# A change to a kernel

A Trainium2 kernel in raw Bass. Each change is traced through the code before it is run; then its result is given, and at the end why.

## The inputs

From the reference program:

~~~python
D_MODEL = 1024
BATCH = 1
SEQ = 512
DEPTH = 2
CHUNK = 64
Q_BLOCK = 128
RMS_EPS = 1e-6
ROPE_THETA = 500000.0
MLA_ROPE_THETA = 10000.0
MACARON_WEIGHT = 0.5
N_MOD = 9
D_FF = 2816
FOX_HEADS = 8
FOX_HD = 64
FOX_GATE_BIAS = 3.0
DSA_HEADS = 8
DSA_HD = 64
DSA_ROT = DSA_HD // 4
IDX_HEADS = 4
IDX_HD = 64
IDX_ROT = IDX_HD // 4
DSA_TOPK_MAX = 256
MLA_HEADS = 8
MLA_NOPE = 128
MLA_ROPE = 64
MLA_V = 128
MLA_Q_LORA = 384
MLA_KV_LORA = 256
MLA_DOWN = MLA_Q_LORA + MLA_KV_LORA + MLA_ROPE
HYB_SIZES = (FOX_HEADS * FOX_HD, FOX_HEADS * FOX_HD, FOX_HEADS * FOX_HD, FOX_HEADS,
             DSA_HEADS * DSA_HD, DSA_HEADS * DSA_HD, DSA_HEADS * DSA_HD,
             IDX_HEADS * IDX_HD, IDX_HEADS, IDX_HD)
HYB_IN = sum(HYB_SIZES)
HYB_OUT = FOX_HEADS * FOX_HD + DSA_HEADS * DSA_HD
N_EVEN = (DEPTH + 1) // 2
N_ODD = DEPTH // 2
D_FF_2 = 4 * D_MODEL
EPS = 1e-6
NEG_BIG = -1e30
M_HEADS = 4
M_DIM = D_MODEL // 16
M_WIDTH = M_HEADS * M_DIM
M_CONV = 4
M_CHUNK = 128
def setup_inputs(seed=0):
    out = dict(first_inputs(seed))
    for name, value in second_inputs(seed + 1).items():
        if name != "x":
            out[name + "_2"] = value
    return out
def setup_inputs(seed=0):
    import zlib
    import numpy as np
    out = dict(_drawn_inputs(seed))
    spreads = {}
    factors = {'norm_g': 5.083,
     'fox_b_f': 3.504,
     'mla_q_norm': 8.0,
     'mla_kv_norm': 8.0,
     'mlstm_norm_g_2': 8.0,
     'diff_q_norm_g_2': 7.515,
     'diff_k_norm_g_2': 7.57,
     'diff_subln_g_2': 4.37,
     'hgrn_lb_param_2': 3.283,
     'hgrn_norm_g_2': 8.0}
    for name, (base, spread) in spreads.items():
        noise = np.random.default_rng([zlib.crc32(name.encode()), seed]).standard_normal(out[name].shape)
        drawn = base * np.exp(spread * noise) if base else spread * noise
        out[name] = __import__('jax').numpy.asarray(drawn.astype(out[name].dtype))
    for name, factor in factors.items():
        out[name] = (out[name] * factor).astype(out[name].dtype)
    return out
~~~

## The kernel

This version passes the check below. Parts that the changes do not touch are left out, as marked.

~~~python
import math
from contextlib import ExitStack
import numpy as np
import concourse.bass as bass
from concourse import mybir
F32 = mybir.dt.float32
F32R = mybir.dt.float32r
I32 = mybir.dt.int32
U32 = mybir.dt.uint32
ALU = mybir.AluOpType
ACT = mybir.ActivationFunctionType
AX = mybir.AxisListType
P = 128
T = 512
NB = T // P
D = 1024
DC = D // P
FF = 2816
FC = FF // P
# ... lines 20 to 24 left out
NEG = -1e30
LOWEST = -3e38
RMS_EPS = 1e-6
FOX_H = 8
DSA_H = 8
IDX_H = 4
MLA_H = 8
# ... lines 32 to 41 stand in the diff
    for name, width in table:
        off[name] = (n, width)
        n += width
    return off, n
COFF, NCONST = _offsets(CONSTS)
COFF2, NCONST2 = _offsets(CONSTS2)
SMALL = [("norm_g", DEPTH * 3 * DC), ("final_g", DC), ("norm1", DEPTH * DC), ("norm2", DEPTH * DC),
# ... lines 49 to 51 left out
SOFF, NSMALL = _offsets(SMALL)
def slab_loop(eng, n, body, chains=(), unroll=RING, peel=None):
# ... lines 54 to 66 left out
        for ch, _ in chains:
# ... lines 68 to 71 left out
class Chain:
    def __init__(self, eng, sem):
        self.eng, self.sem, self.n = eng, sem, 0
        self.it, self.per, self.base = None, 0, 0
# ... lines 76 to 80 left out
        self.it = None
    def __call__(self, ins):
        self.n += 1
        ins.then_inc(self.sem, 1)
        self.eng.wait_ge(self.sem, self.n if self.it is None else self.it * self.per + self.n)
class Place:
    def __init__(self, eng, sems):
        self.eng, self.sems = eng, sems
        self.slab = self.group = self.ada = 0
        self.cut = 0
        self.low = 0
        self.norm = self.sq = self.silu = self.tu = self.ur = 0
        self.rope = self.unit = self.prob = self.head = 0
        self.seen = {}
    def got(self, name, n=1):
        self.seen[name] = self.seen.get(name, 0) + n
        self.eng.wait_ge(self.sems(name), self.seen[name])
    def passed(self, name, n=1):
        self.seen[name] = self.seen.get(name, 0) + n
    def groups_taken(self):
        if self.group:
            self.eng.wait_ge(self.sems("lin_taken0"), (self.group + 1) // 2)
        if self.group > 1:
            self.eng.wait_ge(self.sems("lin_taken1"), self.group // 2)
    def chunk_final(self, c, per):
        g = self.group - DC // per + c // per
        if self.group:
            self.eng.wait_ge(self.sems(f"lin_taken{g % 2}"), g // 2 + 1)
def at(value, it, per):
    return value if isinstance(it, int) else it * per + value
# ... lines 111 to 113 left out
def build(nc, x, small, consts, consts2, pos, adab, w, out):
    with ExitStack() as ctx:
        sems = {}
        def s(name):
            if name not in sems:
                sems[name] = ctx.enter_context(nc.semaphore(name))
            return sems[name]
# ... lines 121 to 126 left out
        def over(name, shape, base, chunk=0):
# ... lines 128 to 130 left out
        big = sb("big", [P, 32, T])
        wk = sb("wk", [P, 6, T])
        tabs = sb("tabs", [P, 4, T])
        ring = sb("ring", [P, RING, SLAB])
        S = sb("S", [P, 2, T])
        E = sb("E", [P, 4, T])
        ET = sb("ET", [P, 2, T])
        ada_in = sb("ada_in", [P, 2, DC * 256])
        ada_acc = sb("ada_acc", [P, 256])
        cst = sb("cst", [P, NCONST])
        sm = sb("sm", [P, NSMALL])
        mod = sb("mod", [P, N_ADA * 2])
        modb = sb("modb", [P, N_ADA * 2])
        gain = sb("gain", [P, DC])
# ... lines 145 to 151 left out
        csil = sb("csil", [P, DC])
        tokw = sb("tokw", [P, 4 * NB])
        u_lo = over("u_lo", [P, DC, T], "u")
        u_hi1 = over("u_hi1", [P, DC, T], "big", 28)
# ... lines 156 to 159 left out
        posi = big[:, 24, :].bitcast(I32)
# ... lines 161 to 163 left out
        LP = [ctx.enter_context(nc.psum_tensor(f"LP{i}", [P, 2, T], F32)) for i in range(2)]
        XB = [ctx.enter_context(nc.psum_tensor(f"XB{i}", [P, T], F32)) for i in range(4)]
        LPF = [t[:, :, :].rearrange("p a b -> p (a b)") for t in LP]
        rts, rstds = [rt[:, :], cst2[:, NCONST2:NCONST2 + T]], [rstd[:, :], cst2[:, NCONST2 + T:NCONST2 + 2 * T]]
        def cc(name, a=0, n=None):
            t, (o, wd) = (cst, COFF[name]) if name in COFF else (cst2, COFF2[name])
            return t[:, o + a:o + (wd if n is None else a + n)]
        def gate_row(rows, i):
            return tmpf[rows, i * T:(i + 1) * T] if i < 4 else tabs[rows, i - 2, :]
        def ones_row(rows, n=T):
            return cc("ones", 0, 1)[rows, :].to_broadcast([rows.stop - rows.start, n])
        def sp_(name, a=0, n=1):
            return sm[:, SOFF[name][0] + a:SOFF[name][0] + a + n]
        def blk(b):
            return slice(b * P, (b + 1) * P)
        def half(i):
            return slice(64 * (i % 2), 64 * (i % 2) + 64)
        def vals(c0, width):
            n = NB * width // T
            return big[:, c0:c0 + n, :].rearrange("p a b -> p (a b)").rearrange("p (t c) -> p t c", c=width)
# ... lines 184 to 195 stand in the diff
        for l in range(DEPTH):
            ORDER += [(f"in{l}", 11, DC * 256, 0, 1), (f"inv{l}", 4, DC * 256, 0, 1), (f"wo{l}", 4, DC * 256, 0, 0)]
            for part in "ab":
                ORDER += [(f"up{l}{part}", 8, DC * 256, 0, 1), (f"down{l}{part}", DC, 16 * P, 0, 1)]
        WIDTH = {name: (n, width, ada) for name, n, width, ada, _ in ORDER}
        CUT = {name for name, _, _, _, two in ORDER if two}
        CUT_SLABS, slabs = [], 0
        for name, n, width, _, two in ORDER:
            CUT_SLABS += [(slabs + k, width) for k in range(n if two else 0)]
# ... lines 205 to 235 stand in the diff
                if name == consts2_at:
                    sp.wait_ge(s("ada_summed"), N_ADA)
                    sp.dma_start(cst2[:, 0:NCONST2], consts2).then_inc(s("const2_in"), 16)
                def load(k, it):
# ... lines 240 to 252 stand in the diff
                pl.slab += n
                pl.ada += n_ada
            sp.wait_ge(s("lin_taken0"), GROUPS // 2 + GROUPS % 2)
            sp.wait_ge(s("lin_taken1"), GROUPS // 2)
            sp.dma_start(out, h[:, :, :]).then_inc(s("out_stored"), 16)
            sp.wait_ge(s("out_stored"), 16)
        @block.tensor
        def _(pe):
            pl = Place(pe, s)
            def mm(o, lhsT, rhs, start=True, stop=True):
                return pe.matmul(o, lhsT=lhsT, rhs=rhs, start=start, stop=stop)
            def ada_sum(a, it):
                pe.wait_ge(s("ada_summed"), at(a + 1, it, RING))
# ... lines 266 to 268 left out
            def linear(name, kind, src, after=None):
                n, width, _ = WIDTH[name]
# ... lines 271 to 277 left out
                def body(k, it):
                    slab, group = pl.slab + k, pl.group + k
                    slot, p = slab % RING, group % 2
                    if group >= 2:
                        pe.wait_ge(s(f"lin_taken{p}"), at(group // 2, it, RING // 2))
                    if cut:
                        pe.wait_ge(s("w_cut"), at(pl.cut + k + 1, it, RING))
                        high, rest = w_hi[:, (pl.cut + k) % 2, 0:width], w_lo[:, slot, 0:width]
                    else:
                        pe.wait_ge(s(f"w_in{slot}"), at(16 * (slab // RING + 1), it, 16))
# ... lines 288 to 315 left out
            def square_sum(n, weights):
                if pl.norm:
                    pe.wait_ge(s("rt_ready"), pl.norm)
# ... lines 319 to 324 left out
            def square_sums(n, weights):
                for i in range(n) if isinstance(n, int) else n:
                    pe.wait_ge(s("rt_ready"), pl.norm - (i > 0))
                    pe.wait_ge(s("sq_ready"), pl.sq + 1)
                    mm(XB[i % 2][:, :], weights, sq[:, i % 2, :]).then_inc(s("sq_used"), 1)
                    pl.sq += 1
                    pl.norm += 1
            def total_sum():
                if pl.norm:
                    pe.wait_ge(s("rt_ready"), pl.norm)
                pl.got("squares_summed")
                mm(XB[0][:, :], cc("ones"), sqa, stop=False)
# ... lines 337 to 344 stand in the diff
                def src(c):
                    if c not in used:
                        used.add(c)
                        pe.wait_ge(s("u_ready"), first + c + 1)
                    return high[:, c, :], u_lo[:, c, :]
                return src
            def hidden_src(n, per=1):
                first, high, low = pl.low, big_r[:, 0:n, :], big_r[:, n:2 * n, :]
                pl.low += n // per
                used = set()
                def src(c):
                    if c // per not in used:
                        used.add(c // per)
                        pe.wait_ge(s("h_cut"), first + c // per + 1)
# ... lines 359 to 365 stand in the diff
                if up == "gu10":
                    ada_sum(N_ADA - 1, 0)
                linear(down + "b", "down", hidden_src(FC // 2))
            def rotate(chunks, weights, ready=None):
                for i, c in enumerate(chunks):
                    if ready:
# ... lines 372 to 374 left out
                    mm(XB[1 + (pl.rope + i) % 2][:, :], weights, big[:, c, :]).then_inc(s("rot_done"), 1)
                pl.rope += len(chunks)
            def attention(heads, score, val, hd, maps=1):
# ... lines 378 to 383 left out
                for n in range(n_units + 3):
                    if n < n_units:
                        hh, qb = divmod(n, NB)
                        for m in range(maps):
# ... lines 388 to 390 left out
                            score(hh, m, qb, XB[k % 2]).then_inc(s("scores_done"), 1)
                    if 0 <= n - 2 < n_units:
# ... lines 393 to 397 left out
                        src = wk[:, 4 + k % 2, :] if maps == 2 else E[:, k % 4, :]
# ... lines 399 to 401 left out
                    if n >= 3:
# ... lines 403 to 406 left out
                            pe.wait_ge(s("o_taken"), g - 1)
                        pe.wait_ge(s("pt_done"), k + 1)
                        o = LP[0][half(hh) if per == 2 else slice(0, P), g % 2, blk(qb)]
                        for b in range(qb + 1):
                            last = mm(o, val(hh, b), ET[:, k % 2, blk(b)], start=b == 0, stop=b == qb)
                        last.then_inc(s("pv_done"), 1)
# ... lines 413 to 432 stand in the diff
            linear("hybv", "tm", src)
            rotate(list(range(DQ, DQ + 8)) + [IQ, IQ + 1, IK], cc("rot16"))
            for b in range(NB):
                last = mm(XB[3][:, 4 * b:4 * b + 4], big[32:36, GT, blk(b)], cc("ident")[32:36, 32:36])
            last.then_inc(s("iw_raw"), 1)
            def fox_score(hh, _, qb, bank):
                W = (qb + 1) * P
                r, o = half(hh), bank[:, 0:(qb + 1) * P]
                mm(o, big[r, FQ + hh // 2, blk(qb)], big[r, FK + hh // 2, 0:W], stop=False)
                one = cc("ident")[0:8, hh:hh + 1]
                mm(o, gate_row(slice(0, 8), 3)[:, blk(qb)], one.to_broadcast([8, W]), start=False, stop=False)
# ... lines 444 to 472 left out
            def mla_score(hh, _, qb, bank):
                W = (qb + 1) * P
# ... lines 475 to 483 left out
            for l in range(DEPTH):
                src = norm(u_hi2)
# ... lines 486 to 488 left out
                pe.wait_ge(s("rt_ready"), pl.norm)
# ... lines 490 to 495 left out
                pe.wait_ge(s("rt_ready"), pl.norm)
# ... lines 497 to 525 left out
                for cp in range(2):
                    if cp:
                        pl.got("em_taken")
                    mm(XB[3][:, :], cc("sel4", cp * P, P)[0:4, :], gate_row(slice(0, 4), 1)).then_inc(s("em_ready"), 1)
# ... lines 530 to 567 left out
                src = norm(u_hi2)
# ... lines 569 to 572 left out
        def _(act):
            pl = Place(act, s)
            def f(o, i, fn, **kw):
                return act.activation(o, i, fn, **kw)
            def rms(srcs, size):
                for c, src in enumerate(srcs):
                    if pl.sq + c >= 2:
                        act.wait_ge(s("sq_used"), pl.sq + c - 1)
                    f(sq[:, c % 2, :], src, ACT.Square).then_inc(s("sq_ready"), 1)
                pl.sq += len(srcs)
                act.wait_ge(s("sq_used"), pl.sq)
                if pl.norm:
                    act.wait_ge(s("rstd_ready"), pl.norm)
                f(rt[:, :], XB[0][:, :], ACT.Sqrt, scale=1.0 / size, bias=cc("eps")).then_inc(s("rt_ready"), 1)
                pl.norm += 1
            def square_one(i, src):
                if pl.sq >= 2:
                    act.wait_ge(s("sq_used"), pl.sq - 1)
                f(sq[:, i % 2, :], src, ACT.Square).then_inc(s("sq_ready"), 1)
                pl.sq += 1
            def root_one(i, used, size):
                act.wait_ge(s("sq_used"), used)
                act.wait_ge(s("rstd_ready"), pl.norm - (i > 0))
# ... lines 596 to 605 left out
            def high(q, it=0):
                slab, width = CUT_SLABS[q]
                slot = slab % RING
                act.wait_ge(s(f"w_in{slot}"), at(16 * (slab // RING + 1), it, 16))
                if q >= 2:
                    act.wait_ge(s("lin_done"), at(CUT_SLABS[q - 2][0] + 1, it, RING))
                f(w_hi[:, q % 2, 0:width], ring[:, slot, 0:width], ACT.Copy).then_inc(s("w_high"), 1)
# ... lines 613 to 627 left out
            def high_input(dst, shift=None):
                for c in range(DC + 1):
# ... lines 630 to 634 left out
                    if c:
                        if shift is not None:
                            pl.got("u_shifted")
                        f(dst[:, c - 1, :], u[:, c - 1, :], ACT.Copy).then_inc(s("u_high"), 1)
                pl.tu += DC
            def hrms(per=1, cut_at=(7,), normed=False):
# ... lines 641 to 655 left out
                if pl.norm:
                    act.wait_ge(s("rstd_ready"), pl.norm)
                f(rt[:, :], XB[0][:, :], ACT.Sqrt, scale=1.0 / D, bias=cc("eps")).then_inc(s("rt_ready"), 1)
# ... lines 659 to 663 left out
            def ffn(l, j, up, down, per=1):
                cut_at = (4, 6) if per == 2 else (7,)
                hrms(per, cut_at)
                high_input(u_hi1, (l * N_MOD + 3 * j) * DC)
                for q in range(len(cut_at), 2):
                    high(pl.cut + q)
                for part in "ab":
                    g0, s0 = pl.group, pl.slab
                    def silu(k, it):
                        act.wait_ge(s("lin_done"), at(s0 + k + 1, it, RING))
                        p = (g0 + k) % 2
# ... lines 675 to 686 stand in the diff
                for n in range(n_units + 2):
                    if n < n_units:
                        W = (n % NB + 1) * P
                        for m in range(maps):
                            k = u0 + n * maps + m
                            act.wait_ge(s("smax_done"), k + 1)
                            if maps == 2:
                                if p0 + n >= 2:
                                    act.wait_ge(s("probs_done"), p0 + n - 1)
                            elif p0 + n >= 4:
# ... lines 697 to 699 left out
                              accum_out=stat[:, k % 4, 1:2]).then_inc(s("exp_done"), 1)
                    if n >= 2:
                        k = p0 + n - 2
                        W = ((n - 2) % NB + 1) * P
                        act.wait_ge(s("transposed"), k + 1)
                        if k >= 2:
                            act.wait_ge(s("pv_done"), k - 1)
# ... lines 707 to 717 stand in the diff
            high_input(u_hi1, (3 * 1) * DC)
            high(pl.cut + 1)
            layer("hyb")
            layer("hybv", last=True)
            def log_sigmoid_parts(row):
                pl.got("gate_abs")
# ... lines 724 to 728 left out
            for n in range(3 * IDX_H):
# ... lines 730 to 732 left out
                W = (n // IDX_H + 2) * P
                f(S[:, n % 2, 0:W], XB[n % 2][:, 0:W], ACT.Relu, scale=0.125).then_inc(s("idx_relu"), 1)
# ... lines 735 to 754 left out
            for l in range(DEPTH):
# ... lines 756 to 797 left out
                for cp in range(2):
                    f(big[:, HQ + cp, :], big[:, HQ + cp, :], ACT.Silu)
                    f(big[:, HG + cp, :], big[:, HG + cp, :], ACT.Silu)
                    f(wk[:, 4, :], big[:, HF + cp, :], ACT.Sigmoid, scale=-1.0).then_inc(s("scalar_chain"), 1)
# ... lines 802 to 805 left out
                    for step in range(1, 10):
# ... lines 807 to 809 left out
                        f(S[:, step % 2, :], wk[:, step % 2, :], ACT.Exp).then_inc(s("ex_ready"), 1)
# ... lines 811 to 815 left out
                for part in "ab":
                    g0, s0, low0 = pl.group, pl.slab, pl.low
                    pl.low += 8
                    def relu(k, it):
                        act.wait_ge(s("lin_done"), at(s0 + k + 1, it, RING))
                        act.wait_ge(s("h_cut"), at(low0 + k - 1, it, RING))
# ... lines 822 to 826 left out
        def _(gp):
            pl = Place(gp, s)
            def rest(q, it=0):
                slab, width = CUT_SLABS[q]
                gp.wait_ge(s("w_high"), at(q + 1, it, RING))
                gp.tensor_tensor(w_lo[:, slab % RING, 0:width], ring[:, slab % RING, 0:width],
                                 w_hi[:, q % 2, 0:width].bitcast(F32), ALU.subtract).then_inc(s("w_cut"), 1)
# ... lines 834 to 849 left out
            def low_hidden(n, per):
                g0, first = pl.group, pl.low
                pl.low += n // per
                def take(k, it):
                    p = (g0 + k) % 2
                    gp.wait_ge(s("h_high"), at(first + k + 1, it, RING))
# ... lines 856 to 858 left out
                    src = tmp[:, p, (2 - per) * T:2 * T].rearrange("p (a b) -> p a b", a=per)
# ... lines 860 to 862 left out
            def squares(cut_at=(7,)):
                h0 = pl.seen.get("h_squared", 0)
                for c in range(1, DC):
                    if c == DC - 1:
                        gp.nop().then_inc(s("squares_summed"), 1)
# ... lines 868 to 872 left out
                    gp.wait_ge(s("h_squared"), h0 + c + 1)
                    gp.tensor_tensor(sqa, sqa, sq[:, c % 2, :], ALU.add).then_inc(s("sq_added"), 1)
# ... lines 875 to 886 left out
            def ffn(up, down, cut_at=(7,)):
                first_input(u_hi1, cut_at)
                for part in "ab":
                    layer(up + part, low_hidden(FC // 2, 1))
                    layer(down + part, last=part == "b")
            def turn(chunks, t):
                for i, c in enumerate(chunks):
                    k = pl.rope + i
                    if k >= 2:
                        gp.wait_ge(s("rope_done"), k - 1)
# ... lines 897 to 903 stand in the diff
            layer("hybv", last=True)
            turn(list(range(DQ, DQ + 8)) + [IQ, IQ + 1, IK], tabs[:, 1, :])
            skip("hybo")
            ffn("gu01", "dn01", (4, 6))
            ffn("gu10", "dn10")
            first_input(u_hi1)
            layer("mlad", last=True)
            skip("mlaq", "mlak", "mlav", "mlao")
            turn([KR] + list(range(QR, QR + 4)), tabs[:, 3, :])
            ffn("gu11", "dn11", (4, 6))
            gp.wait_ge(s("const2_in"), 16)
            squares()
            for l in range(DEPTH):
# ... lines 917 to 922 left out
                for cp in range(2):
                    pl.got("h_kb")
                    for step in range(10):
                        k = (l * 2 + cp) * 10 + step
                        if step == 0:
                            gp.nop().then_inc(s("z_ready"), 1)
# ... lines 929 to 931 left out
                        if k >= 2:
                            gp.wait_ge(s("level_mm"), 2 * (k - 1))
# ... lines 934 to 940 left out
                for part in "ab":
                    layer(f"up{l}{part}", low_hidden(16, 2))
                    layer(f"down{l}{part}", last=part == "b")
        @block.vector
        def _(dve):
            pl = Place(dve, s)
            link = Chain(dve, s("vector_chain"))
            tt, ts, stt = dve.tensor_tensor, dve.tensor_scalar, dve.scalar_tensor_tensor
            def ada_acc_(a, it):
# ... lines 950 to 961 stand in the diff
            def ada_take(a, it):
                dve.wait_ge(s("ada_col"), at(a + 1 - UP0, it, RING))
                if isinstance(it, int):
                    o, b = mod[:, 2 * a:2 * a + 2], modb[:, 2 * a:2 * a + 2]
                else:
                    o, b = (t[:, bass.ds(it * 2 * RING + 2 * a, 2)] for t in (mod, modb))
                tt(o, XB[3][:, 0:2], b, ALU.add).then_inc(s("ada_done"), 1)
            def take(name, body):
                n = WIDTH[name][0]
                n_ada = beside(pl, name)
                def one(k, it):
                    dve.wait_ge(s("lin_done"), at(pl.slab + k + 1, it, RING))
                    body(k, it, (pl.group + k) % 2)
                    if n_ada == n or k < n_ada:
                        ada_take(UP0 + pl.ada + k, it)
                        a = UP0 + 1 + pl.ada + k
                        if a < N_ADA or not isinstance(it, int):
                            ada_acc_(a, it)
                slab_loop(dve, n, one, chains=[(link, DC - 1)] if n_ada == n else (),
                          peel=4 if pl.slab == 0 else n_ada if 0 < n_ada < n else None)
                pl.slab += n
                pl.group += n
                pl.ada += n_ada
            def dyn(t, k, it, step, n):
                a = step * k
                return slice(a, a + n) if isinstance(it, int) else bass.ds(it * step * RING + a, n)
            def root(i=0):
                dve.wait_ge(s("rt_ready"), pl.norm + 1)
# ... lines 990 to 997 stand in the diff
                pl.tu += DC
            def mod_vec(l, j):
                return mod[:, (l * N_MOD + j) * DC:(l * N_MOD + j + 1) * DC]
            def ada_ready(n):
                dve.wait_ge(s("ada_done"), n)
            def mod_in(l, j):
# ... lines 1004 to 1010 stand in the diff
            def cut_hidden(k, it, p, first, per, product):
                if first + k >= 2:
                    dve.wait_ge(s("h_cut"), at(first + k - 1, it, RING))
                o = tmp[:, p, (2 - per) * T:2 * T].rearrange("p (a b) -> p a b", a=per)
                product(o).then_inc(s(f"lin_taken{p}"), 1)
                dve.wait_ge(s(f"lin_taken{p}"), at((pl.group + k) // 2 + 1, it, RING // 2))
                ts(big_r[:, dyn(big, k, it, per, per), :], o, 1.0, None, ALU.mult).then_inc(s("h_high"), 1)
            def hidden(k, it, p):
                dve.wait_ge(s("silu_done"), at(pl.silu + k + 1, it, RING))
                cut_hidden(k, it, p, pl.low, 1, lambda o:
                           tt(o, tmp[:, p, 0:T].unsqueeze(1), LP[p][:, 1:2, :], ALU.mult))
            def position_table(i):
                C1 = 6.28125
                C2 = float(np.float32(2 * math.pi - C1).view(np.int32) & ~0xfff and
                           (np.array(2 * math.pi - C1, np.float32).view(np.int32) & np.int32(~0xfff)).view(np.float32))
# ... lines 1026 to 1045 stand in the diff
                lb = sp_("lb", 0, 4)
                link(tt(st[:, 16:18], lb[:, 0:2], lb[:, 2:4], ALU.max))
                for l in range(DEPTH):
                    ins = tt(st[:, 18 + 2 * l:20 + 2 * l], lb[:, 2 * l:2 * l + 2], st[:, 16:18], ALU.subtract)
                ins.then_inc(s("lb_shifted"), 1)
                pl.got("lb_exp")
                link(tt(st[:, 26:28], st[:, 22:24], st[:, 24:26], ALU.add))
                link(dve.reciprocal(st[:, 28:30], st[:, 26:28]))
                for l in range(DEPTH):
                    link(tt(st[:, 30 + 2 * l:32 + 2 * l], st[:, 22 + 2 * l:24 + 2 * l], st[:, 28:30], ALU.mult))
# ... lines 1056 to 1071 left out
            def ffn(l, j, up, down):
# ... lines 1073 to 1075 left out
                def add(k, it, p):
                    at_ = dyn(h, k, it, 1, 1)
                    o, g = h[:, at_, :], gate[:, at_]
                    stt(o, LP[p][:, 0:1, :], g, o, ALU.mult, ALU.add).then_inc(s(f"lin_taken{p}"), 1)
                for part in "ab":
                    take(up + part, hidden)
                    pl.silu += FC // 2
                    pl.low += FC // 2
                    if up + part == "gu10b":
                        ada_take(N_ADA - 1, 0)
                    if up + part == "gu11a":
# ... lines 1087 to 1093 stand in the diff
                    for i in range(2):
                        c = 2 * k + i
                        ins = stt(h[:, c, :], LP[p][:, i, :], gate[:, c:c + 1], h[:, c, :], ALU.mult, ALU.add)
                    ins.then_inc(s(f"lin_taken{p}"), 1)
                take(name, add)
            def plain(dst0):
                def body(k, it, p):
                    ts(big[:, bass.ds(it * 2 * RING + 2 * k + dst0, 2) if not isinstance(it, int)
# ... lines 1102 to 1109 left out
            def turn(chunks, t):
                for i, c in enumerate(chunks):
# ... lines 1112 to 1115 left out
                    tt(big[:, c, :], wk[:, k % 2, :], S[:, k % 2, :], ALU.add).then_inc(s("rope_done"), 1)
                pl.rope += len(chunks)
                dve.wait_ge(s("rope_done"), pl.rope)
            def attention(heads, scale, hd, mask, dst, maps=1, lam=None, beside=None):
# ... lines 1120 to 1122 left out
                def out_of(g):
                    dve.wait_ge(s("pv_done"), p0 + (g + 1) * per * NB)
                    dve.tensor_copy(u[:, dst + g, :], LP[0][:, (h0 + g) % 2, :]).then_inc(s("o_taken"), 1)
                for n in range(n_units + 3):
                    if n < n_units:
                        qb = n % NB
                        W = (qb + 1) * P
# ... lines 1130 to 1139 left out
                    if 1 <= n <= n_units:
                        i = n - 1
                        W = (i % NB + 1) * P
# ... lines 1143 to 1150 left out
                        else:
# ... lines 1152 to 1156 left out
                            stt(wk[:, 4 + k % 2, 0:W], E[:, (2 * k + 1) % 4, 0:W], stat[:, q % 4, 3:4],
                                wk[:, 3, 0:W], ALU.mult, ALU.add).then_inc(s("probs_done"), 1)
# ... lines 1159 to 1161 left out
                        out_of((n - 2) // (per * NB) - 1)
                pl.unit += n_units * maps
                pl.prob += n_units
                pl.head += heads // per
            def log_sigmoid(src, rows, bias):
                link(ts(gate_row(rows, 0), src, bias, None, ALU.add))
                link(ts(gate_row(rows, 1), gate_row(rows, 0), 0.0, None, ALU.min))
# ... lines 1169 to 1183 stand in the diff
            take("hyb", plain(0))
            take("hybv", tokens([fv[:, :, 0:256], fv[:, :, 256:512], dv[:, :, 0:256], dv[:, :, 256:512]]))
            turn(list(range(DQ, DQ + 8)) + [IQ, IQ + 1, IK], tabs[:, 0, :])
            r8 = slice(0, 8)
            log_sigmoid(big[0:8, GT, :], r8, sp_("foxb")[0:8, :])
            link(dve.tensor_tensor_scan(gate_row(r8, 1), ones_row(r8), gate_row(r8, 0), 0.0,
                                        ALU.mult, ALU.add))
            link(ts(gate_row(r8, 3), gate_row(r8, 1), 8.0, None, ALU.mult))
            ts(gate_row(r8, 0), gate_row(r8, 1), -8.0, None, ALU.mult).then_inc(s("cum_ready"), 1)
            pl.got("iw_raw")
            link(ts(tokw[:, :], XB[3][:, 0:16], 0.5, None, ALU.mult))
            def causal(qb, W):
# ... lines 1196 to 1200 left out
            for qb in range(1, NB):
                W, sc = (qb + 1) * P, scores(qb)
                for i in range(IDX_H):
# ... lines 1204 to 1206 left out
                    if i == 0:
                        ins = ts(sc, S[:, n % 2, 0:W], iwc, None, ALU.mult)
                    else:
                        ins = stt(sc, S[:, n % 2, 0:W], iwc, sc, ALU.mult, ALU.add)
                    ins.then_inc(s("idx_used"), 1)
                    dve.wait_ge(s("idx_used"), n + 1)
                link(tt(sc, sc, chunked(qb, W), ALU.add))
            def select(r):
# ... lines 1215 to 1217 left out
                src = work if i else sc
# ... lines 1219 to 1243 left out
            for c0, n, name in ((CQ, 3, "q_norm"), (CKV, 2, "kv_norm")):
                root()
                for c in range(n):
                    ins = stt(big[:, c0 + c, :], big[:, c0 + c, :], sp_(name, c), rstd[:, :], ALU.mult, ALU.mult)
                ins.then_inc(s("latent_ready"), 1)
# ... lines 1249 to 1258 left out
            for l in range(DEPTH):
# ... lines 1260 to 1275 left out
                def conv(c):
# ... lines 1277 to 1281 left out
                    for d in (1, 2, 3):
                        ins = stt(y[:, d:T], xx[:, 0:T - d], tap[3 - d], y[:, d:T], ALU.mult, ALU.add)
                        if d < 3:
                            link(ins)
                    ins.then_inc(s("conv_raw"), 1)
# ... lines 1287 to 1310 left out
                for n in range(4 * NB + 1):
                    if n < 4 * NB:
                        hh, b = divmod(n, NB)
                        if b == 0:
                            pl.got("g_ready")
                            dve.tensor_copy(wk[:, hh % 2, :], XB[0][:, :]).then_inc(s("g_taken"), 1)
# ... lines 1317 to 1319 left out
                    if n:
                        i = n - 1
                        hh, b = divmod(i, NB)
                        W = T - b * P
# ... lines 1324 to 1330 left out
                for cp in range(2):
                    pl.got("em_ready")
                    dve.tensor_copy(wk[:, 2, :], XB[3][:, :]).then_inc(s("em_taken"), 1)
# ... lines 1334 to 1337 left out
                    tt(u[:, cp, :], wk[:, 3, :], LP[0][:, cp, :], ALU.mult).then_inc(s("m_mix"), 1)
# ... lines 1339 to 1342 left out
                for cp in range(2):
# ... lines 1344 to 1354 left out
                    def exponents(step):
# ... lines 1356 to 1361 left out
                        tt(X[:, :, 1, :], Bv[:, :, 1, :], ref, ALU.subtract).then_inc(s("x_ready"), 1)
                    exponents(1)
                    for step in range(10):
                        if 1 <= step < 9:
                            exponents(step + 1)
                        for j in range(2):
# ... lines 1368 to 1373 left out
                            if step == 0:
                                ins = tt(ad, m, bk, ALU.mult)
                            elif step < 8:
                                ins = dve.copy_predicated(ad, m.bitcast(U32), bk)
                            elif step == 8:
                                dve.tensor_copy(tmp[:, j, 0:P], bank[:, 0:P])
                                ins = dve.tensor_copy(tmp[:, j, 640:768], bank[:, P:2 * P])
                            else:
                                ins = dve.tensor_copy(tmp[:, j, P:640], bank[:, :])
                            ins.then_inc(s("level_taken"), 1)
# ... lines 1384 to 1396 left out
                def square(k, it, p):
                    dve.wait_ge(s("silu_done"), at(pl.silu + k + 1, it, RING))
                    cut_hidden(k, it, p, pl.low, 2, lambda o: tt(o, o, LP[p][:, :, :], ALU.mult))
                def add1(k, it, p):
                    o = h[:, dyn(h, k, it, 1, 1), :]
                    tt(o, o, LP[p][:, 0:1, :], ALU.add).then_inc(s(f"lin_taken{p}"), 1)
# ... lines 1403 to 1471 left out
def kernel(**inp):
# ... lines 1473 to 1475 left out
    small = np.zeros((P, NSMALL), np.float32)
    def put(name, v, at=0, rows=P):
# ... lines 1478 to 1496 left out
    W = {"ada": np.concatenate([_fm(a["ada_w"][l]) for l in range(DEPTH)])}
    for l in range(DEPTH):
        for j in range(2):
            g, up, dn = (a[k][l, j] for k in ("ffn_w_gate", "ffn_w_up", "ffn_w_down"))
# ... lines 1501 to 1519 left out
    for l in range(DEPTH):
# ... lines 1521 to 1526 left out
        for i, part in enumerate("ab"):
            at = slice(i * FF2 // 2, (i + 1) * FF2 // 2)
            W[f"up{l}{part}"] = _fm(a["w_up_2"][l][:, at])
            W[f"down{l}{part}"] = _down(a["w_down_2"][l][at])
    consts, consts2 = _const_table(a["diff_lambda_2"])
# ... lines 1532 to 1548 left out
    got = r.results[0]["out"]
    return np.ascontiguousarray(got.transpose(1, 0, 2).reshape(D, T).T)[None]
~~~

## The check

Each version is built for the chip and then run in the instruction-level simulator with its race detector on. The run must end, and the outputs must be finite and agree with the reference within bounds. A version can fail by a data race, a semaphore race, a deadlock, NaN or inf, wrong values, a read of memory that it has not written, or a refusal by the build. The simulator fills memory that was never written with NaN and refuses most reads of bytes that still belong to an earlier tile.

## Change 1, to the kernel above

~~~diff
--- before.py
+++ after.py
@@ -32,10 +32,12 @@
 DIFF_H = 4
 RING = 4
 SLAB = 16 * P
-UP0 = 10
+UP0 = 8
+FIRST = 6
 N_ADA = DEPTH * N_MOD * D // 256
-CONSTS = [("ident", P), ("ones", P), ("blk64", P), ("rot16", P), ("rot64", P),
-          ("causal", T), ("chunk", T), ("sel4", 2 * P), ("invf16", 1), ("invf64", 1), ("eps", 1)]
+CONSTS = [("ones", P), ("eps", 1), ("invf16", 1), ("invf64", 1), ("ident", P), ("blk64", P), ("rot16", P),
+          ("rot64", P), ("causal", T), ("chunk", T), ("sel4", 2 * P)]
+EARLY = P + 3
 CONSTS2 = [("tri", P), ("levels", 8 * P), ("diff_cos", T), ("diff_sin", T), ("lam", DEPTH * 4 * 64)]
 def _offsets(table):
     off, n = {}, 0
@@ -184,12 +186,12 @@
         fv, dv = vals(FV, T), vals(DV, T)
         mv = [vals(MV + 2 * i, 256) for i in range(3)] + [tmpf[:, 0:1024].rearrange("p (t c) -> p t c", c=256)]
         xv, av, hv = vals(XV, 256), vals(AV, T), vals(HV, 256)
-        def ffn_order(up, down, ada):
-            return [(up + "a", FC // 2, DC * 256, ada, 1), (down + "a", DC, FC // 2 * P, 0, 1),
+        def ffn_order(up, down, ada, more=0):
+            return [(up + "a", FC // 2, DC * 256, ada, 1), (down + "a", DC, FC // 2 * P, more, 1),
                     (up + "b", FC // 2, DC * 256, ada, 1), (down + "b", DC, FC // 2 * P, 0, 1)]
-        ORDER = ffn_order("gu00", "dn00", 1)
+        ORDER = ffn_order("gu00", "dn00", FC // 2, 2)
         ORDER += [("hyb", 10, DC * 256, 0, 1), ("hybv", 4, DC * 256, 0, 1), ("hybo", 4, DC * 256, 0, 0)]
-        ORDER += ffn_order("gu01", "dn01", 1) + ffn_order("gu10", "dn10", 1)
+        ORDER += ffn_order("gu01", "dn01", FC // 2) + ffn_order("gu10", "dn10", FC // 2)
         ORDER += [("mlad", 3, DC * 256, 0, 1), ("mlaq", 6, 3 * 256, 0, 0), ("mlak", 4, 2 * 256, 0, 0),
                   ("mlav", 4, 2 * 256, 0, 0), ("mlao", 4, DC * 256, 0, 0)]
         ORDER += ffn_order("gu11", "dn11", 0)
@@ -205,31 +207,51 @@
             slabs += n
         def beside(pl, name):
             n, _, ada = WIDTH[name]
-            return min(n, N_ADA - (UP0 + 1) - pl.ada) if ada else 0
+            return min(ada, N_ADA - (UP0 + 1) - pl.ada) if ada else 0
+        def ada_home(a):
+            if a < FIRST:
+                return big[:, 4 * a:4 * a + 4, :].rearrange("p a b -> p (a b)")
+            return ada_in[:, a % 2, :]
         def first_ada(eng, a):
-            if a < RING:
-                eng.wait_ge(s(f"ada_ring{a}"), 16)
-                return ring[:, a, :]
-            eng.wait_ge(s(f"ada_in{a % 2}"), 16 * (a // 2 - 1))
-            return ada_in[:, a % 2, :]
+            if a < FIRST:
+                eng.wait_ge(s(f"ada_first{a}"), 16)
+            else:
+                eng.wait_ge(s(f"ada_in{a % 2}"), 16)
+            return ada_home(a)
         block = ctx.enter_context(nc.Block())
         @block.sync
         def _(sp):
             pl = Place(sp, s)
-            for dst, src in ((sm[:, :], small), (cst[:, :], consts), (posi, pos), (modb[:, :], adab)):
-                sp.dma_start(dst, src).then_inc(s("const_in"), 16)
             def load_ada(a, it):
-                if a < RING:
-                    sp.dma_start(ring[:, a, 0:DC * 256], w["ada"][a]).then_inc(s(f"ada_ring{a}"), 16)
+                if a < FIRST:
+                    sp.dma_start(ada_home(a), w["ada"][a]).then_inc(s(f"ada_first{a}"), 16)
                     return
-                if a >= RING + 2:
+                if a >= FIRST + 2:
                     sp.wait_ge(s("ada_summed"), at(a - 1, it, RING))
                 src = w["ada"][a] if isinstance(it, int) else w["ada"][it * RING + a]
                 sp.dma_start(ada_in[:, a % 2, :], src).then_inc(s(f"ada_in{a % 2}"), 16)
-            for a in range(UP0 - 2):
-                load_ada(a, 0)
-                if a == RING + 1:
-                    sp.dma_start(h[:, :, :], x).then_inc(s("x_in"), 16)
+            def load_first(slab):
+                name, _, width, _, _ = ORDER[0]
+                sp.dma_start(ring[:, slab, 0:width], w[name][slab]).then_inc(s(f"w_in{slab}"), 16)
+            sp.dma_start(sm[:, :], small).then_inc(s("small_in"), 16)
+            load_ada(0, 0)
+            load_ada(1, 0)
+            sp.dma_start(cst[:, 0:EARLY], consts[:, 0:EARLY]).then_inc(s("early_in"), 16)
+            load_ada(2, 0)
+            load_ada(3, 0)
+            sp.dma_start(h[:, :, :], x).then_inc(s("x_in"), 16)
+            load_ada(4, 0)
+            load_first(0)
+            load_ada(5, 0)
+            load_ada(6, 0)
+            load_ada(7, 0)
+            sp.dma_start(modb[:, :], adab).then_inc(s("bias_in"), 16)
+            load_first(1)
+            sp.dma_start(posi, pos).then_inc(s("pos_in"), 16)
+            load_first(2)
+            sp.dma_start(cst[:, EARLY:], consts[:, EARLY:]).then_inc(s("const_in"), 16)
+            load_first(3)
+            load_ada(UP0, 0)
             consts2_at = "gu11a"
             for name, n, width, _, _ in ORDER:
                 n_ada = beside(pl, name)
@@ -240,13 +262,8 @@
                     slab = pl.slab + k
                     if slab >= RING:
                         sp.wait_ge(s("lin_done"), at(slab - RING + 1, it, RING))
-                    else:
-                        sp.wait_ge(s("ada_summed"), slab + 1)
-                    src = w[name][k] if isinstance(it, int) else w[name][it * RING + k]
-                    sp.dma_start(ring[:, slab % RING, 0:width], src).then_inc(s(f"w_in{slab % RING}"), 16)
-                    if slab == 0:
-                        for a in range(UP0 - 2, UP0 + 1):
-                            load_ada(a, 0)
+                        src = w[name][k] if isinstance(it, int) else w[name][it * RING + k]
+                        sp.dma_start(ring[:, slab % RING, 0:width], src).then_inc(s(f"w_in{slab % RING}"), 16)
                     if n_ada == n or k < n_ada:
                         load_ada(UP0 + 1 + pl.ada + k, it)
                 slab_loop(sp, n, load, peel=4 if pl.slab == 0 else n_ada if 0 < n_ada < n else None)
@@ -337,8 +354,9 @@
                 pl.got("h_squared", DC)
                 mm(XB[0][:, :], cc("ones"), sq[:, (DC - 1) % 2, :], start=False).then_inc(s("total_ready"), 1)
                 pl.norm += 1
-            def norm(high):
-                total_sum()
+            def norm(high, summed=False):
+                if not summed:
+                    total_sum()
                 first = pl.ur
                 pl.ur += DC
                 used = set()
@@ -359,7 +377,7 @@
                     return high[:, c, :], low[:, c, :]
                 return src
             def ffn(up, down):
-                src = norm(u_hi1)
+                src = norm(u_hi1, up == "gu00")
                 linear(up + "a", "fm", src)
                 linear(down + "a", "down", hidden_src(FC // 2))
                 linear(up + "b", "fm", src)
@@ -413,20 +431,25 @@
                 pl.unit += n_units * maps
                 pl.prob += n_units
                 pl.head += heads // per
-            pe.wait_ge(s("const_in"), 64)
             pe.wait_ge(s("cond_ready"), 1)
-            for a in range(0, UP0, 2):
-                wa = first_ada(pe, a)
-                if a:
-                    pe.wait_ge(s("ada_done"), a)
-                for f in range(2):
-                    for c in range(DC):
-                        mm(XB[3][:, f:f + 1], wa[:, c * 256 + f * P:c * 256 + f * P + P],
-                           csil[:, c:c + 1], start=c == 0, stop=c == DC - 1)
-                pl.got("ada_acc")
-                for f in range(2):
-                    last = mm(XB[3][:, 2 + f:3 + f], ada_acc[:, f * P:(f + 1) * P], cc("ones", 0, 1))
-                last.then_inc(s("ada_summed"), 2)
+            for a in range(UP0):
+                o = XB[3][:, 2 * a:2 * a + 2]
+                if a % 2 == 0:
+                    wa = first_ada(pe, a)
+                    for f in range(2):
+                        for c in range(DC):
+                            last = mm(o[:, f:f + 1], wa[:, c * 256 + f * P:c * 256 + f * P + P],
+                                      csil[:, c:c + 1], start=c == 0, stop=c == DC - 1)
+                else:
+                    if a == 1:
+                        pe.wait_ge(s("early_in"), 16)
+                    pl.got("ada_acc")
+                    for f in range(2):
+                        last = mm(o[:, f:f + 1], ada_acc[:, f * P:(f + 1) * P], cc("ones", 0, 1))
+                last.then_inc(s("ada_summed"), 1)
+                if a == 5:
+                    total_sum()
+            pe.wait_ge(s("const_in"), 16)
             ffn("gu00", "dn00")
             src = norm(u_hi1)
             linear("hyb", "fm", src)
@@ -675,12 +698,20 @@
                         f(tmp[:, p, 0:T], LP[p][:, 0, :], ACT.Silu).then_inc(s("silu_done"), 1)
                     layer(up + part, silu)
                     pl.low += FC // 2
+                    if up + part == "gu00b":
+                        angles(2)
                     if up + part == "gu11a":
                         pl.got("lb_shifted")
                         f(st[:, 22:26], st[:, 18:22], ACT.Exp).then_inc(s("lb_exp"), 1)
                         pl.got("lam_dots")
                         f(st[:, 46:50], st[:, 42:46], ACT.Exp).then_inc(s("lam_exp"), 1)
                     layer(down + part, last=part == "b")
+                    if up + part == "gu00a":
+                        angles(0)
+            def angles(first):
+                for i in range(first, first + 2):
+                    pl.got("ang_ready")
+                    f(tabs[:, i, :], big[:, 26 + i % 2, :], ACT.Sin).then_inc(s("tab_ready"), 1)
             def attention(heads, scale, hd, maps=1):
                 n_units = heads * NB
                 u0, p0 = pl.unit, pl.prob
@@ -707,11 +738,9 @@
                         f(ET[:, k % 2, 0:W], XB[2 + k % 2][:, 0:W], ACT.Copy).then_inc(s("pt_done"), 1)
                 pl.unit += n_units * maps
                 pl.prob += n_units
-            act.wait_ge(s("const_in"), 64)
+            act.wait_ge(s("small_in"), 16)
             f(csil[:, :], sp_("cond", 0, DC), ACT.Silu).then_inc(s("cond_ready"), 1)
-            for i in range(4):
-                pl.got("ang_ready")
-                f(tabs[:, i, :], wk[:, 4 + i % 2, :], ACT.Sin).then_inc(s("tab_ready"), 1)
+            act.wait_ge(s("early_in"), 16)
             act.wait_ge(s("x_in"), 16)
             ffn(0, 0, "gu00", "dn00")
             hrms()
@@ -897,7 +926,6 @@
                     gp.wait_ge(s("rot_done"), k + 1)
                     gp.tensor_tensor(S[:, k % 2, :], big[:, c, :], t, ALU.mult).then_inc(s("rope_cos"), 1)
                 pl.rope += len(chunks)
-            gp.wait_ge(s("const_in"), 64)
             ffn("gu00", "dn00")
             first_input(u_hi1)
             layer("hyb")
@@ -950,12 +978,19 @@
                 if a < UP0:
                     wv, done = first_ada(dve, a), "ada_acc"
                 else:
-                    dve.wait_ge(s(f"ada_in{a % 2}"), at(16 * (a // 2 - 1), it, 16 * RING // 2))
+                    dve.wait_ge(s(f"ada_in{a % 2}"), at(16 * (a // 2 - FIRST // 2 + 1), it, 16 * RING // 2))
                     wv, done = ada_in[:, a % 2, :], "ada_summed"
-                link(ts(ada_acc[:, :], wv[:, 0:256], csil[:, 0:1], None, ALU.mult))
+                part = XB[2][:, 0:256]
+                if 1 < a <= UP0:
+                    dve.wait_ge(s("ada_acc"), a // 2)
+                elif a > UP0:
+                    dve.wait_ge(s("ada_summed"), at(a, it, RING))
+                link(ts(part, wv[:, 0:256], csil[:, 0:1], None, ALU.mult))
                 for c in range(1, DC):
-                    ins = stt(ada_acc[:, :], wv[:, c * 256:(c + 1) * 256], csil[:, c:c + 1], ada_acc[:, :],
-                              ALU.mult, ALU.add)
+                    if c == DC - 1 and 1 < a < UP0:
+                        dve.wait_ge(s("ada_summed"), a - 1)
+                    ins = stt(part if c < DC - 1 else ada_acc[:, :], wv[:, c * 256:(c + 1) * 256], csil[:, c:c + 1],
+                              part, ALU.mult, ALU.add)
                     if c < DC - 1:
                         link(ins)
                 ins.then_inc(s(done), 1)
@@ -990,8 +1025,9 @@
                 pl.norm += 1
                 dve.reciprocal(rstds[i % 2], rts[i % 2]).then_inc(s("rstd_ready"), 1)
                 dve.wait_ge(s("rstd_ready"), pl.norm)
-            def scale_in(dst, gains):
-                root()
+            def scale_in(dst, gains, rooted=False):
+                if not rooted:
+                    root()
                 for c in range(DC):
                     stt(dst[:, c, :], h[:, c, :], gains[:, c:c + 1], rstd[:, :], ALU.mult, ALU.mult)\
                         .then_inc(s("u_scaled"), 1)
@@ -1004,7 +1040,7 @@
                 ada_ready(min(N_ADA, ((l * N_MOD + 3 * j + 2) * DC) // 2))
                 link(stt(gain[:, :], mod_vec(l, 3 * j + 1), 1.0, sp_("norm_g", (l * 3 + j) * DC, DC),
                          ALU.add, ALU.mult))
-                scale_in(u, gain)
+                scale_in(u, gain, rooted=l == 0 and j == 0)
             def mod_gate(l, j, weight):
                 ada_ready(min(N_ADA, ((l * N_MOD + 3 * j + 3) * DC) // 2))
                 link(ts(gate[:, :], mod_vec(l, 3 * j + 2), weight, None, ALU.mult))
@@ -1026,20 +1062,22 @@
                 C3 = 2 * math.pi - C1 - C2
                 MAGIC = 1.5 * 2 ** 23
                 if i == 0:
-                    link(dve.tensor_copy(wk[:, 0, :], posi))
+                    dve.wait_ge(s("pos_in"), 16)
+                    link(dve.tensor_copy(big[:, 25, :], posi))
+                x0, x1, x2 = (big[:, c, :] for c in (25, 22, 23))
                 for freq, quarter in ((("invf16", 0), ("invf16", 1), ("invf64", 0), ("invf64", 1))[i],):
-                    o = 4 + i % 2
+                    o = big[:, 26 + i % 2, :]
                     if i >= 2:
                         dve.wait_ge(s("tab_ready"), i - 1)
-                    link(ts(wk[:, 1, :], wk[:, 0, :], cc(freq), None, ALU.mult))
-                    link(ts(wk[:, 2, :], wk[:, 1, :], 1 / (2 * math.pi), 0.25 * quarter, ALU.mult, ALU.add))
-                    link(ts(wk[:, 2, :], wk[:, 2, :], MAGIC, None, ALU.add))
-                    link(ts(wk[:, 2, :], wk[:, 2, :], MAGIC, None, ALU.subtract))
-                    link(stt(wk[:, 1, :], wk[:, 2, :], -C1, wk[:, 1, :], ALU.mult, ALU.add))
-                    link(stt(wk[:, 1, :], wk[:, 2, :], -C2, wk[:, 1, :], ALU.mult, ALU.add))
-                    link(stt(wk[:, 1, :], wk[:, 2, :], -C3, wk[:, 1, :], ALU.mult, ALU.add))
-                    link(ts(wk[:, 1, :], wk[:, 1, :], math.pi / 2 * quarter, -3.1415925, ALU.add, ALU.max))
-                    ts(wk[:, o, :], wk[:, 1, :], 3.1415925, None, ALU.min).then_inc(s("ang_ready"), 1)
+                    link(ts(x1, x0, cc(freq), None, ALU.mult))
+                    link(ts(x2, x1, 1 / (2 * math.pi), 0.25 * quarter, ALU.mult, ALU.add))
+                    link(ts(x2, x2, MAGIC, None, ALU.add))
+                    link(ts(x2, x2, MAGIC, None, ALU.subtract))
+                    link(stt(x1, x2, -C1, x1, ALU.mult, ALU.add))
+                    link(stt(x1, x2, -C2, x1, ALU.mult, ALU.add))
+                    link(stt(x1, x2, -C3, x1, ALU.mult, ALU.add))
+                    link(ts(x1, x1, math.pi / 2 * quarter, -3.1415925, ALU.add, ALU.max))
+                    ts(o, x1, 3.1415925, None, ALU.min).then_inc(s("ang_ready"), 1)
                     dve.wait_ge(s("ang_ready"), i + 1)
             def second_block_constants():
                 dve.wait_ge(s("const2_in"), 16)
@@ -1087,7 +1125,13 @@
                         second_block_constants()
                     if part == "a":
                         mod_gate(l, j, 0.5)
+                        if up == "gu00":
+                            position_table(0)
+                            position_table(1)
                     take(down + part, add)
+                    if up + part == "gu00a":
+                        position_table(2)
+                        position_table(3)
             def residual(l, j, name):
                 mod_gate(l, j, 1.0)
                 def add(k, it, p):
@@ -1169,15 +1213,16 @@
                 stt(gate_row(rows, 2), gate_row(rows, 0), -1.0, gate_row(rows, 0), ALU.mult, ALU.max).then_inc(s("gate_abs"), 1)
                 pl.got("gate_ln")
                 link(tt(gate_row(rows, 0), gate_row(rows, 1), gate_row(rows, 2), ALU.subtract))
-            dve.wait_ge(s("const_in"), 64)
+            dve.wait_ge(s("small_in"), 16)
             dve.wait_ge(s("cond_ready"), 1)
-            for a in range(0, UP0, 2):
-                ada_acc_(a + 1, 0)
-                if a < 8:
-                    position_table(a // 2)
-                dve.wait_ge(s("ada_summed"), a + 2)
-                tt(mod[:, 2 * a:2 * a + 4], XB[3][:, 0:4], modb[:, 2 * a:2 * a + 4], ALU.add)\
-                    .then_inc(s("ada_done"), 2)
+            for a in range(1, UP0, 2):
+                if a == 7:
+                    root()
+                ada_acc_(a, 0)
+            dve.wait_ge(s("const_in"), 16)
+            dve.wait_ge(s("bias_in"), 16)
+            dve.wait_ge(s("ada_summed"), UP0)
+            tt(mod[:, 0:2 * UP0], XB[3][:, 0:2 * UP0], modb[:, 0:2 * UP0], ALU.add).then_inc(s("ada_done"), UP0)
             ffn(0, 0, "gu00", "dn00")
             pl.got("tab_ready", 4)
             mod_in(0, 1)
~~~

### Trace

1. Hunks in order.
 - UP0 goes from 10 to 8 and FIRST=6 is new. CONSTS is reordered and EARLY=P+3.
 - `ffn_order` now carries ada counts, with 2 beside dn00a. `beside` takes min(ada, rest).
 - `ada_home` puts slabs 0..5 in `big` chunks 0..23. `first_ada` and `load_ada` are renumbered.
 - SP startup is a hand-ordered DMA list with semaphores small_in, early_in, x_in, bias_in, pos_in, const_in, ada_first0..5. `load` skips slabs 0..3.
 - PE: `norm(summed)`. The startup loop puts a in XB[3] columns 2a..2a+1, with `total_sum` after a=5.
 - ACT: `angles(0)` after dn00a, `angles(2)` after the gu00b silu layer, reading big 26/27. It waits on small_in and early_in. GpSimd drops its const wait.
 - DVE: `ada_acc_` keeps partials in XB[2]. `scale_in(rooted)`. `position_table` works in big 22, 23, 25..27 and is called around dn00a. The startup makes one `mod` add.

2. Ada counts. N_ADA=72, so 72-9=63 go beside slabs. gu00a 11, dn00a 2, gu00b 11 make 24; gu01 gives 22, total 46; gu10a 11 and gu10b 6 make 63. `ada_sum(N_ADA-1, 0)` and `ada_take(N_ADA-1, 0)` finish 71. For the SP wait at gu11a, PE gives 8 increments of ada_summed and DVE gives a=8..71, 64 more, which makes 72. It is met.

3. Is modulation ready when used? mod_in(0,0) needs ada_done 8, and the one add gives 8. mod_gate(0,2) needs 12; after gu00a it is 19. mod_in(0,1) needs 20 and has 8+24=32. The second FFN needs (6+2)*8/2=32, exactly 32. So the two slabs beside dn00a keep the old count.

4. Ada slots and waits.
 - a=6 waits ada_in0>=16 and a=7 waits ada_in1>=16. For a=8, 16*(4-3+1)=32, the second load of slot 0.
 - load_ada(8) waits ada_summed>=7, so PE has finished a=6 before the slot is overwritten, and no later DMA can fill the earlier wait. load_ada(9) waits 8, which covers DVE's read of a=7. load_ada(10) waits 9, which DVE gives at the end of a=8.
 - In a loop trip four slabs give two per slot, and the wait grows by 16*4//2=32.

5. DVE partials in XB[2]. a=3 waits ada_acc>=1, a=5 waits 2, a=7 waits 3, a=8 waits 4. Each equals the number of earlier finished sums, so the first write to XB[2] follows the last read. At c=7, a=3 waits ada_summed>=2, which means PE has read ada_acc for a=1; a=5 waits 4 and a=7 waits 6. For a>UP0 the wait is ada_summed>=a, the previous sum's own increment, and ada_col in `ada_take` covers PE's read of ada_acc. Links per slab remain 1+6=7=DC-1, matching `chains=[(link, DC - 1)]`. The instruction has one PSUM tensor input (`part`) and fp32 output, legal by the Trainium skill's PSUM page.

6. Does another engine meet XB[2] during these sums? Rotate and attention use it, yet printed FFN code does not. Before gu01, `out_of` waits on pv_done, PE reached that after pt_done, and ACT raised pt_done after reading XB[2+k%2]. After gu10, PE reaches the mla rotate only through groups DVE took after its last sum. No bank collision is seen.

7. XB[3] at startup. Sixteen one-column groups run one after another. Each start clears bits of the bank but no data (PSUM page), and no group is open across another's start, so finished columns stay. DVE reads 0:16 after ada_summed>=8. PE next writes the bank in ada_sum(8), which needs ada_summed 9; that increment comes from ada_acc_(8), whose call is left out. PE's own a=7 increment is what DVE waited for, and DVE waits on ada_done in `mod_in`.

8. Startup cycle? DVE before a=7 does `root()`, waiting rt_ready 1. ACT needs total_ready; PE gives it after a=5, which needs ada_acc 3, given by DVE a=5 before root. PE's total_sum waits on GpSimd's squares, fed by ACT after x_in and early_in. ACT cuts in `hrms` need w_in0, a DMA SP issued before any wait. SP's first wait is at load_ada(8), behind const_in and all four weights. No cycle. PE's pl.norm is 1 and DVE's is 1; the `summed` and `rooted` flags each skip exactly one repeat.

9. Constants. PE's first `ones` read waits on early_in at a=1, and ACT's eps is behind early_in. DVE reads invf16 with no direct early_in wait. Is it ordered? `dve.wait_ge(s("ada_summed"), UP0)` follows PE's early_in wait, so it is. Identity and other tables: PE and DVE wait const_in 16. modb: bias_in. posi: pos_in. h: DVE is behind rt_ready from ACT, which waited for x_in. The filling of the table is left out; `cc` goes by name.

10. `big` overlap. Slabs 0..5 fill chunks 0..23, and posi is 24. Hidden data uses 0..21, written by DVE after ada_summed 8, and by GpSimd after h_high. u_hi1 starts at 28 and runs eight chunks, through wk 0..3, still read by PE in gu00b; the angles therefore left wk, and 22, 23, 25..27 miss both. Chunks 22 and 23 were part of slab 5, which only DVE read. The places of w_hi and sqa are left out; neither moved. Cut weights live beside hyb's writes into `big`.

11. Angles. DVE makes 0 and 1 before dn00a; ACT reads them after dn00a's layer. Table 2 rewrites chunk 26 after tab_ready>=1, table 3 rewrites 27 after >=2. DVE blocks there after taking all of dn00a, so PE and ACT can finish dn00a. ACT's angles(2) needs ang_ready 3 and 4, made before gu00b. Then `pl.got("tab_ready", 4)` orders hyb's writes to `big`; GpSimd's read of tabs follows rot_done from PE, behind DVE.

12. SP slabs. Slabs 0..3 are loaded once, the peel of 4 makes these trips static, and slab 4 waits lin_done 1. dn00a starts at slab 11 with peel 2: trips 0 and 1 load a=20, 21, the rest have k>=2 and load none. DVE uses the same peel, takes 19 and 20, and sums 20 and 21. PE's body for a "down" layer is left out, so whether it sums ada there cannot be seen; it takes its count from printed `beside` only by presumption.

13. Weighing: every printed count, slot and order closes. The riskiest new access is DVE's angle scratch in `big` 22..27 during gu00, closed by the hidden range 0..21, u_hi1 at 28, and `pl.got("tab_ready", 4)`. What remains is the unseen ada handling in PE's down layer and the unseen overlays; a hang on ada_col would come first if that handling were missing. The forecast is a pass.

Verdict before the run: it passes the check (chance of passing: 80 in 100).

### Result

The version passed the check. It also gave the right result on a Trainium2 chip.

## Why change 1 passed

A near version failed with a data race:

~~~text
RaceCondition: Single-core race (core 0)
WRITE(XB2) without proper synchronization with prior op READ(XB2) which is DVE instruction #8, but this WRITE is only synchronized with DVE instructions through #7.
[cut]
~~~

From that version to this one:

~~~diff
--- before.py
+++ after.py
@@ -982,4 +982,8 @@
                     wv, done = ada_in[:, a % 2, :], "ada_summed"
                 part = XB[2][:, 0:256]
+                if 1 < a <= UP0:
+                    dve.wait_ge(s("ada_acc"), a // 2)
+                elif a > UP0:
+                    dve.wait_ge(s("ada_summed"), at(a, it, RING))
                 link(ts(part, wv[:, 0:256], csil[:, 0:1], None, ALU.mult))
                 for c in range(1, DC):
~~~

The easiest place to break is the DVE partial sum, now kept in `part = XB[2][:, 0:256]` and reused by every slab. In `ada_acc_(1, 0)` the first `ts` and the `stt` for c=1..6 make seven linked instructions. The eighth, at c=7, reads `part`, writes `ada_acc` and is not linked; it only raises `ada_acc`. The next slab, a=3, begins with `link(ts(part, ...))`, which overwrites XB2.

The near version has no wait between the two that covers the read. Its message says so: the write is "only synchronized with DVE instructions through #7" while the prior read is "#8". That count fits the pair a=1, c=7 and a=3, `ts`; the message does not name the slabs, so the pair is likely.

The passing version has `if 1 < a <= UP0: dve.wait_ge(s("ada_acc"), a // 2)`, which gives 1, 2, 3, 4 for a=3, 5, 7, 8. After that `dve.wait_ge(s("ada_summed"), at(a, it, RING))` waits for the increment of the previous sum. The wait at c=7 on `ada_summed` comes after the `ts`, and guards `ada_acc` against PE's read, not `part`.

The rule comes from the message: program order on DVE alone does not order a write after an earlier read. The chip gave the right result with the waits; no chip run without them is shown.

The trace in hindsight. Step 5 decided it: it names the reuse of XB[2] and recounts the waits 1, 2, 3, 4, which are among the lines the near version lacks. Step 3 has one false name: "mod_gate(0,2) needs 12". The call with need 12 is for l=0, j=0, (0+0+3)*8/2=12, and reads `mod_vec(0, 2)`; j=2 would need (6+3)*8/2=36. The 19 available still covers 12. Steps 7, 9, 10 and 12 leave doubts on left-out lines: the call of `ada_acc_(8)`, the table filling, the overlays, and PE's ada sums in a down layer. The pass settles that none of them breaks this version; the overlay addresses remain unprinted.

To carry over. When a running sum moves to a scratch buffer reused by each call, check that the first write of the next call waits for the last, unlinked instruction that reads it, not just for the links before it.
